# A change to a kernel

A Trainium2 kernel in Tile for eight cores. Each change is traced through the code before it is run; then its result is given, and at the end why.

## The inputs

From the reference program:

~~~python
D_MODEL = 1024
BATCH = 1
SEQ = 1024
DEPTH = 1
GRID_W = 64
CTX_LEN = 256
HEAD_DIM = 64
N_Q_HEADS = 12
N_KV_HEADS = 4
Q_PER_KV = N_Q_HEADS // N_KV_HEADS
ATTN_WIDTH = N_Q_HEADS * HEAD_DIM
KV_WIDTH = N_KV_HEADS * HEAD_DIM
N_FOURIER_GROUPS = 4
FOURIER_GROUP_DIM = 64
FOURIER_WIDTH = N_FOURIER_GROUPS * FOURIER_GROUP_DIM
MIX_WIDTH = FOURIER_WIDTH + ATTN_WIDTH
IN_WIDTH = FOURIER_WIDTH + ATTN_WIDTH + 2 * KV_WIDTH
Q_BLOCK = 128
ROPE_BASE = 10000.0
N_EXPERTS = 16
EC_CAPACITY_FACTOR = 2
D_EXPERT = 2048
N_MOD = 6
NORM_EPS = 1e-6
kernel_name = "hymba_fnet_gqa_ec_moe_dit"
_drawn_inputs = setup_float32
def setup_float32(seed: int = 0) -> dict:
    key = jax.random.key(0)
    ks = jax.random.split(key, 20)
    f32 = jnp.float32
    nrm = lambda k, shp, s: jax.random.normal(k, shp, f32) * s
    return {
        "x": nrm(ks[0], (BATCH, SEQ, D_MODEL), 1.0),
        "c": nrm(ks[1], (BATCH, D_MODEL), 1.0),
        "ctx": nrm(ks[2], (BATCH, CTX_LEN, D_MODEL), 1.0),
        "c_ctx": nrm(ks[3], (D_MODEL,), 1.0),
        "w_mod": nrm(ks[4], (DEPTH, D_MODEL, N_MOD * D_MODEL), 0.5 * D_MODEL ** -0.5),
        "b_mod": nrm(ks[5], (DEPTH, N_MOD * D_MODEL), 0.02),
        "norm_mix_g": 1.0 + nrm(ks[6], (DEPTH, D_MODEL), 0.1),
        "norm_ffn_g": 1.0 + nrm(ks[7], (DEPTH, D_MODEL), 0.1),
        "w_in": nrm(ks[8], (DEPTH, D_MODEL, IN_WIDTH), D_MODEL ** -0.5),
        "w_four": nrm(ks[9], (DEPTH, N_FOURIER_GROUPS, FOURIER_GROUP_DIM, FOURIER_GROUP_DIM), FOURIER_GROUP_DIM ** -0.5),
        "q_norm_g": 1.0 + nrm(ks[10], (DEPTH, HEAD_DIM), 0.1),
        "k_norm_g": 1.0 + nrm(ks[11], (DEPTH, HEAD_DIM), 0.1),
        "w_out": nrm(ks[12], (DEPTH, MIX_WIDTH, D_MODEL), MIX_WIDTH ** -0.5),
        "w_router": nrm(ks[13], (DEPTH, D_MODEL, N_EXPERTS), D_MODEL ** -0.5),
        "w_gate": nrm(ks[14], (DEPTH, N_EXPERTS, D_MODEL, D_EXPERT), D_MODEL ** -0.5),
        "w_up": nrm(ks[15], (DEPTH, N_EXPERTS, D_MODEL, D_EXPERT), D_MODEL ** -0.5),
        "w_down": nrm(ks[16], (DEPTH, N_EXPERTS, D_EXPERT, D_MODEL), D_EXPERT ** -0.5),
        "final_norm_g": 1.0 + nrm(ks[17], (D_MODEL,), 0.1),
    }
def setup_float32(seed=0):
    import zlib
    import numpy as np
    out = dict(_drawn_inputs(seed))
    spreads = {}
    factors = {'ctx': 8.0,
     'c_ctx': 3.504,
     'b_mod': 4.156,
     'norm_mix_g': 4.409,
     'norm_ffn_g': 3.05,
     'q_norm_g': 8.0,
     'k_norm_g': 8.0}
    for name, (base, spread) in spreads.items():
        noise = np.random.default_rng([zlib.crc32(name.encode()), seed]).standard_normal(out[name].shape)
        drawn = base * np.exp(spread * noise) if base else spread * noise
        out[name] = __import__('jax').numpy.asarray(drawn.astype(out[name].dtype))
    for name, factor in factors.items():
        out[name] = (out[name] * factor).astype(out[name].dtype)
    return out
def setup_inputs():
    return {k: jnp.asarray(v).astype(jnp.bfloat16) for k, v in setup_float32(0).items()}
~~~

## The kernel

This version passes the check below. Parts that the changes do not touch are left out, as marked.

~~~python
import numpy as np
import concourse.bass as bass
import concourse.tile as tile
from concourse import mybir
F32, F16, BF, I32 = mybir.dt.float32, mybir.dt.float16, mybir.dt.bfloat16, mybir.dt.int32
ALU = mybir.AluOpType
ACT = mybir.ActivationFunctionType
AX = mybir.AxisListType.X
GROUPS = [list(range(8))]
EPS = 1e-6
ALLAX = ("core_a", "core_b", "hbm")
def input_shard_spec():
    return {
        "c": (None, ALLAX),
        "c_ctx": (ALLAX,),
        "w_mod": (None, ALLAX, None),
        "w_four": (None, ("core_a", "core_b"), None, None),
        "w_gate": (None, ALLAX, None, None),
        "w_up": (None, ALLAX, None, None),
        "w_down": (None, ALLAX, None, None),
    }
def _rope_tables():
# ... lines 23 to 26 left out
    for ax, pos in ((0, t // 64), (1, t % 64)):
        ang = pos[:, None] * fr[None]
        o = 32 * ax
        c[:, o:o + 16] = np.cos(ang)
# ... lines 31 to 34 left out
def _bcast_dram(ap_row, n):
    return ap_row.partition_broadcast(n)
def kernel(tc, ins, outs):
    nc = tc.nc
    out = outs[0]
    V, S, P, T, SP = nc.vector, nc.scalar, nc.gpsimd, nc.tensor, nc.sync
    ident = np.eye(128)
    k = np.arange(128)
    m_, n_ = np.arange(1024)[:, None], np.arange(512)[None, :]
    ang = 2 * np.pi * ((m_ * n_) % 1024) / 1024.0
    ctab = np.concatenate([np.cos(ang) / 32, np.sin(ang) / 32], 1).astype(np.float16)
    a64 = 2 * np.pi * ((np.arange(64)[:, None] * np.arange(64)[None]) % 64) / 64.0
    cs64 = np.concatenate([np.cos(a64) / 8, -np.sin(a64) / 8], 1).astype(np.float16)
    sgn = np.stack([np.ones(128), 1.0 - 2.0 * (k & 1)]).astype(np.float32)[:, :, None]
    tok = 512 * (k[None, :, None] // 64) + 64 * np.arange(8)[:, None, None] + k[None, :, None] % 64
    tix = np.concatenate([np.full((8, 128, 16), -1024), np.broadcast_to(1023 - tok, (8, 128, 16))], 2).astype(np.int32)
    d_id32 = nc.inline_tensor(ident.astype(np.float32), name="c_id32")
    d_id16 = nc.inline_tensor(ident.astype(np.float16), name="c_id16")
    d_iota = nc.inline_tensor(np.tile(k[None], (128, 1)).astype(np.float16), name="c_iota")
# ... lines 54 to 65 left out
    with contextlib.ExitStack() as es:
        es.enter_context(with_ms)
        mp = es.enter_context(tc.tile_pool(name="m", bufs=1))
        tp = es.enter_context(tc.tile_pool(name="tmp", bufs=2))
        pp = es.enter_context(tc.tile_pool(name="ps", bufs=1, space=bass.MemoryType.PSUM))
        K = 1024
        def A(name, shape, dt, off):
            return mp.tile(shape, dt, name=name, offset=off)
        def big(nm):
            return pp.tile([128, 1024], F32, name=nm, tag="big", bufs=2)
        def big16(nm, dt):
            return pp.tile([128, 2048], dt, name=nm, tag="big", bufs=2)
        def sm(nm):
            return pp.tile([128, 512], F32, name=nm, tag="sm", bufs=4)
        def sm16(nm, dt):
            return pp.tile([128, 1024], dt, name=nm, tag="sm", bufs=4)
        cur = [160 * K]
        def PA(name, shape, dt):
            sz = int(np.prod(shape[1:])) * (4 if dt in (F32, I32) else 2)
            o = cur[0]
            cur[0] = o + (sz + 31) // 32 * 32
            return A(name, shape, dt, o)
        id32 = PA("id32", [128, 128], F32)
        id16 = PA("id16", [128, 128], F16)
        idbf = PA("idbf", [128, 128], BF)
        iota = PA("iota", [128, 128], F16)
        tixt = PA("tixt", [128, 32], I32)
        hid0 = PA("hid0", [128, 16, 128], BF)
# ... lines 94 to 96 left out
        h2all = PA("h2all", [128, 8, 1024], BF)
        affo = PA("affo", [128, 8, 4], F32)
        rnk = PA("rnk", [128, 2, 8], F32)
        ohT = PA("ohT", [128, 2, 1024], BF)
        xeT = PA("xeT", [128, 8, 256], BF)
# ... lines 102 to 107 left out
        def SMC(n):
            o = _sm[0]
            _sm[0] += n
            assert _sm[0] <= 256
            return small[:, o:o + n]
# ... lines 113 to 144 left out
        def after(ld, target):
            tc.add_manual_dep(ld.ins, target.ins.name, mybir.DependencyInfo(mybir.DependencyClass.Sync, mybir.DependencyReason.DATA), reason="order")
# ... lines 147 to 152 left out
        c2 = tp.tile([128, 2], BF, name="c2", tag="c2", bufs=1)
        S.dma_start(c2[:, 0:1], ins["c"][0, :].unsqueeze(1))
        S.dma_start(c2[:, 1:2], ins["c_ctx"][:].unsqueeze(1))
        bm24 = tp.tile([24, 128], BF, name="bm24", tag="bm24", bufs=1)
# ... lines 157 to 159 left out
        qkg = tp.tile([128, 2, 64], BF, name="qkg", tag="qkg", bufs=1)
# ... lines 161 to 176 left out
        def x_tile(t):
            pt = sm16(f"pxt{t}", BF)
            for kk in range(8):
                T.transpose(pt[:, 128 * kk:128 * kk + 128], x_sb[:, t, 128 * kk:128 * kk + 128], idbf[:])
            if t == 6:
                fst["pxt6"] = pt
                return
            if t == 0:
                fst['pxt0'] = pt
            else:
                V.tensor_copy(xT[:, :, 128 * t:128 * t + 128], pt[:].rearrange("p (k n) -> p k n", k=8))
        fst = {}
        def x_sq(t):
            junk = tp.tile([128, 1024], BF, name=f"junk{t}", tag="junk", bufs=2)
            S.activation(junk[:], x_sb[:, t, :], ACT.Square, accum_out=ss[:, t:t + 1])
        def x_rstd(a, b):
            S.activation(rstd[:, a:b], ss[:, a:b], ACT.Ln, scale=1.0 / 1024, bias=eps_t[:, 0:1])
            S.activation(rstd[:, a:b], rstd[:, a:b], ACT.Exp, scale=-0.5)
        cs = tp.tile([128, 2], F32, name="cs", tag="cs", bufs=1)
        S.activation(cs[:], c2[:], ACT.Exp, scale=-1.0)
        V.tensor_scalar(cs[:], cs[:], 1.0, None, ALU.add)
        V.reciprocal(cs[:], cs[:])
        V.tensor_tensor(cs[:], cs[:], c2[:], ALU.mult)
        c4 = tp.tile([128, 2, 2], F16, name="c4", tag="c4", bufs=1)
        V.tensor_copy(c4[:, 0, :], cs[:])
        V.tensor_tensor(c4[:, 1, :], cs[:], c4[:, 0, :], ALU.subtract)
        wz_ = []
        def warm0(n):
            pz = sm(f"pv{len(wz_)}")
            wz_.append(1)
            for _ in range(n):
                T.matmul(pz[:], idbf[:], wmod[:, 0:512], start=True, stop=True)
        warm0(3)
        pm = sm("pm")
        for b in range(16):
            T.matmul(pm[:, 4 * b:4 * b + 4], wmod[:, 128 * b:128 * b + 128], c4[:].rearrange("p a b -> p (a b)"), start=True, stop=True)
        part1 = tp.tile([128, 32], F32, name="part1", tag="part1", bufs=1)
        ipart1 = V.tensor_reduce(part1[:].rearrange("p (b c) -> p b c", c=2), pm[:, 0:64].rearrange("p (b h c) -> p b c h", h=2, c=2), axis=AX, op=ALU.add)
# ... lines 215 to 218 left out
        V.tensor_copy(gq[:, 0, 0, :], qkg[:, 0, :])
        V.tensor_scalar(gq[:, 1, 0, :], qkg[:, 1, :], 8.0, None, ALU.mult)
        gv = gq[:].rearrange("p k s (a f j) -> p k s a f j", a=2, f=2)
        for kq in range(2):
# ... lines 223 to 237 left out
        cs64t = tp.tile([64, 128], F16, name="cs64t", tag="cs64t", bufs=1)
        w4 = tp.tile([64, 64], BF, name="w4", tag="w4", bufs=1)
        sg = SMC(1)
        bm40 = tp.tile([40, 128], BF, name="bm40", tag="bm40", bufs=1)
        wrb = tp.tile([128, 8, 16], BF, name="wrb", tag="wrb", bufs=1)
# ... lines 243 to 247 left out
        SP.dma_start(wrb[:], ins["w_router"][0].rearrange("(k p) e -> p k e", p=128))
        SP.dma_start(iota[:], d_iota[:, :])
        SP.dma_start(tixt[:], d_tix[bass.ds(pid, 1), :, :].rearrange("a p n -> (a p) n"))
        SP.dma_start(gfin[:], _bcast_dram(ins["final_norm_g"][:], 128))
        Wg = [[None] * 4 for _ in range(2)]
        Wu = [[None] * 4 for _ in range(2)]
        Wd = [[None] * 4 for _ in range(2)]
        def load_gu(e, which, q, off):
            src = ins["w_gate" if which == 0 else "w_up"]
            t = A(f"w{which}_{e}_{q}", [128, 8, 512], BF, off)
            i = SP.dma_start(t[:], src[0, e].rearrange("(k p) f -> p k f", p=128)[:, :, 512 * q:512 * q + 512])
            (Wg if which == 0 else Wu)[e][q] = t
            return i
        def load_d(e, q, off):
            t = A(f"wd_{e}_{q}", [128, 4, 1024], BF, off)
            i = SP.dma_start(t[:], ins["w_down"][0, e].rearrange("(k p) d -> p k d", p=128)[:, 4 * q:4 * q + 4, :])
            Wd[e][q] = t
            return i
# ... lines 266 to 270 left out
        bcol = tp.tile([128, 24], F32, name="bcol", tag="bcol", bufs=1)
        V.tensor_copy(bcol[:], pb[:, 0:24])
        mcol = tp.tile([128, 16, 2], F32, name="mcolm", tag="mcolm", bufs=1)
        V.tensor_reduce(mcol[:], mod1[:].rearrange("p r (b c) -> p b c r", c=2), axis=AX, op=ALU.add)
        V.tensor_tensor(mcol[:], mcol[:], bcol[:, 0:16].unsqueeze(2).broadcast_to([128, 16, 2]), ALU.add)
        acol = tp.tile([128, 8, 2], F32, name="acol", tag="acol", bufs=1)
        V.scalar_tensor_tensor(acol[:], mcol[:, 8:16, :], 1.0, bcol[:, 16:24].unsqueeze(2).broadcast_to([128, 8, 2]), ALU.add, ALU.mult)
        sh4 = tp.tile([128, 8, 2, 2], F16, name="sh4", tag="sh4", bufs=1)
        V.tensor_copy(sh4[:, :, 0, :], mcol[:, 0:8, :])
        imcol = V.tensor_tensor(sh4[:, :, 1, :], mcol[:, 0:8, :], sh4[:, :, 0, :], ALU.subtract)
        pw = sm("pw")
        for kk in range(8):
            T.matmul(pw[0:4, 0:384], sh4[:, kk].rearrange("p a b -> p (a b)"), win[:, kk, :], start=kk == 0, stop=kk == 7)
        for kk in range(8):
            S.activation(whi[:, kk, 0:256], win[:, kk, 0:256], ACT.Copy, scale=acol[:, kk, 0:1])
            V.scalar_tensor_tensor(wlo[:, kk, :], win[:, kk, 0:256], acol[:, kk, 0:1], whi[:, kk, 0:256], ALU.mult, ALU.subtract)
            if kk < 4:
                P.tensor_scalar(whi[:, kk, 256:384], win[:, kk, 256:384], acol[:, kk, 0:1], None, ALU.mult)
        for kk in range(4, 8):
            V.tensor_scalar(whi[:, kk, 256:384], win[:, kk, 256:384], acol[:, kk, 0:1], None, ALU.mult)
        S.copy(xT[:, :, 0:128], fst['pxt0'][:].rearrange('p (k n) -> p k n', k=8))
        S.copy(shw4[:], pw[0:4, 0:384])
# ... lines 293 to 299 left out
        def tabs(i2):
            for tab, s_ in ((tabS, 1), (tabC, 0)):
                P.tensor_tensor(tab[:, 2 * i2:2 * i2 + 2, 3, :], rope[:, 2 * i2:2 * i2 + 2, 64 * s_:64 * s_ + 64], gq[:, 1, s_, :].unsqueeze(1).broadcast_to([128, 2, 64]), ALU.mult)
                for t in range(2 * i2, 2 * i2 + 2):
                    P.tensor_tensor(tab[:, t, 0:3, :], rope[:, t:t + 1, 64 * s_:64 * s_ + 64].broadcast_to([128, 3, 64]), gq[:, 0, s_:s_ + 1, :].broadcast_to([128, 3, 64]), ALU.mult)
        tabs(0)
        win3 = win[:].rearrange("p k (a b) -> p k a b", b=128)
        for kk in range(8):
            P.tensor_scalar(whc[:, kk, :].rearrange("p (a b) -> p a b", a=2), win3[:, kk, 1:3, 64:128], acol[:, kk, 1:2], None, ALU.mult)
        def qkv(t):
            own, ctx = t < 4, t >= 8
            ps = sm(f"qkv{t}")
            for kk in range(8):
                xt = xT[:, kk, 128 * t:128 * t + 128]
                if ctx:
                    T.matmul(ps[:, 0:128], xt, whc[:, kk, :], start=kk == 0, stop=False)
                    T.matmul(ps[:, 0:64], xt, wlc[:, kk, :], start=False, stop=kk == 7)
                else:
                    c0 = 0 if own else 192
                    T.matmul(ps[:, c0:384], xt, whi[:, kk, c0:384], start=kk == 0, stop=False)
                    T.matmul(ps[:, c0:256], xt, wlo[:, kk, c0:256], start=False, stop=kk == 7)
            return ps
        ps0 = qkv(0)
        pw2 = big("pw2")
        T.matmul(pw2[:, 0:384], sel_t[:, 0:128], shw4[:], start=True, stop=True)
        T.matmul(pw2[:, 512:576], sel_t[:, 128:256], shw4[:, 192:256], start=True, stop=True)
        T.matmul(pw2[:, 576:640], sel_t[:, 128:256], shw4[:, 320:384], start=True, stop=True)
        S.copy(shw[:, 0:384], pw2[:, 0:384])
        S.copy(shw[:, 384:512], pw2[:, 512:640])
        def qev(t, ps):
            own, ctx = t < 4, t >= 8
            rs = rstd[:, t:t + 1]
            if own:
                V.scalar_tensor_tensor(qk[:, t, :], ps[:, 0:256], rs, shw[:, 0:256], ALU.mult, ALU.add)
            elif ctx:
                V.scalar_tensor_tensor(kraw[:, t - 4, :], ps[:, 0:64], rs, shw[:, 384:448], ALU.mult, ALU.add)
                V.scalar_tensor_tensor(vf[:, t, 64:128], ps[:, 64:128], rs, shw[:, 448:512], ALU.mult, ALU.add)
            else:
                V.scalar_tensor_tensor(kraw[:, t - 4, :], ps[:, 192:256], rs, shw[:, 192:256], ALU.mult, ALU.add)
            if not ctx:
                V.scalar_tensor_tensor(vf[:, t, 0:128], ps[:, 256:384], rs, shw[:, 256:384], ALU.mult, ALU.add)
        hss = [tp.tile([128, 8], F32, name=f"hs{i}", tag="hs", bufs=5) for i in range(5)]
        def rope_norm1(i, src, C, S_, n):
            N = 64 * n
            hs = hss[i]
            co = 128 * max(i - 2, 0)
            sq = sqb[:, i % 2 if i < 2 else 0, co:co + N]
            S.activation(sq, src, ACT.Square)
            t1 = t1b[:, i % 2 if i < 2 else 0, co:co + N]
            P.tensor_tensor(t1, src, C, ALU.mult)
            t2 = t2b[:, 128 * max(i - 2, 0):128 * max(i - 2, 0) + N]
            def vw(a):
                return a.rearrange("p (m f j) -> p m f j", f=2, j=16)
# ... lines 353 to 355 left out
        def rope_norm1b(hs, sq, n):
            V.tensor_reduce(hs[:, 0:n], sq.rearrange("p (h d) -> p h d", d=64), axis=AX, op=ALU.add)
            S.activation(hs[:, 0:n], hs[:, 0:n], ACT.Ln, bias=eps_t[:, 1:2])
            S.activation(hs[:, 0:n], hs[:, 0:n], ACT.Exp, scale=-0.5)
        def rope_norm2(i, n):
            N = 64 * n
            co = 128 * max(i - 2, 0)
            hs, t1, t2 = hss[i], t1b[:, i % 2 if i < 2 else 0, co:co + N], t2b[:, co:co + N]
            V.tensor_tensor(t1, t1, t2, ALU.add)
            t13 = t1.rearrange("p (h d) -> p h d", d=64)
            V.tensor_tensor(t13, t13, hs[:, 0:n].unsqueeze(2).broadcast_to([128, n, 64]), ALU.mult)
            return t13
        def fl(ap):
            names = " ".join("abcdef"[:len(ap.shape) - 1])
            return ap.rearrange(f"p {names} -> p ({names})")
        def own1(i):
            return rope_norm1(i, fl(qk[:, 2 * i:2 * i + 2]), fl(tabC[:, 2 * i:2 * i + 2]), fl(tabS[:, 2 * i:2 * i + 2]), 8)
        def own2(i):
            t4 = rope_norm2(i, 8).rearrange("p (t h) d -> p t h d", h=4)
            for u in range(2):
                t = 2 * i + u
                S.copy(rxo[:, t, :, 0:64], t4[:, u])
                P.tensor_copy(rxo[:, t, 3, 65:128], t4[:, u, 3, 0:63])
                P.tensor_tensor(rxo[:, t, 0:3, 65:128], t4[:, u, 0:3, 0:63], rxo[:, t, 0:3, 0:63], ALU.subtract)
        def own3(i):
            pq = big16(f"pq{i}", F16)
            for u in range(2):
                for hd in range(4):
                    T.transpose(pq[:, 256 * hd + 128 * u:256 * hd + 128 * u + 128], rxo[:, 2 * i + u, hd, :], id16[:])
            S.copy(kTo[:, 256 * i:256 * i + 256], pq[:, 768:1024])
            if i:
                own3b(i, pq)
            return pq
        def own3b(i, pq):
            S.copy(qT[:, :, 256 * i:256 * i + 256], pq[:, 0:768].rearrange("p (h n) -> p h n", h=3))
        KG = [(0, 2), (2, 4), (4, 6)]
        def oth1(g):
            a, b = KG[g]
            return rope_norm1(2 + g, fl(kraw[:, a:b]), fl(tabCo[:, a:b]), fl(tabSo[:, a:b]), b - a)
        def oth2(g):
            a, b = KG[g]
            t13 = rope_norm2(2 + g, b - a)
            S.copy(rxk[:, a:b, 0:64], t13)
            P.tensor_copy(rxk[:, a:b, 65:128], t13[:, :, 0:63])
        def oth3(g):
            a, b = KG[g]
            pq = (sm16 if g == 1 else big16)(f"pqo{g}", F16)
            for u in range(a, b):
                T.transpose(pq[:, 128 * (u - a):128 * (u - a) + 128], rxk[:, u, :], id16[:])
            S.copy(kTx[:, 128 * a:128 * b], pq[:, 0:128 * (b - a)])
        def kTs(j):
            return kTo[:, 128 * j:128 * j + 128] if j < 4 else kTx[:, 128 * j - 512:128 * j - 384]
        Mcs = tp.tile([64, 128], F16, name="Mcs", tag="Mcs", bufs=1)
        def fourier_t():
            pM = sm("pM")
            T.matmul(pM[0:64, 0:64], cs64t[:, 0:64], w4[:], start=True, stop=True)
            T.matmul(pM[0:64, 64:128], cs64t[:, 64:128], w4[:], start=True, stop=True)
            pf = sm16("pf", F16)
            for t in range(8):
                T.transpose(pf[0:64, 128 * t:128 * t + 128], vf[:, t, 0:64], id16[:])
            fst["pf"] = pf
            fst["pM"] = pM
        def fourier_c():
            S.copy(Mcs[:], fst["pM"][0:64, 0:128])
            S.copy(fT[:], fst["pf"][0:64, :])
        def fourier_prep2():
            for u in range(2):
                pfc = sm(f"pfc{u}")
                for t in range(4 * u, 4 * u + 4):
                    T.matmul(pfc[:, 128 * (t - 4 * u):128 * (t - 4 * u) + 128], fT[:, 128 * t:128 * t + 128], Mcs[:], start=True, stop=True)
                S.activation(fcs[:, 4 * u:4 * u + 4, :].rearrange("p t n -> p (t n)"), pfc[:], ACT.Copy, scale=sg)
        o_tok = A("o_tok", [128, 4, 256], F16, 100 * K)
        w_out = ins["w_out"][0]
        ct = A("ct", [128, 8, 1024], F16, 16 * K)
        def mod2_mm():
            pm2 = sm("pm2")
            for b in range(32):
                T.matmul(pm2[:, 2 * b:2 * b + 2], wmod[:, 2048 + 128 * b:2176 + 128 * b], c4[:, :, 0], start=True, stop=True)
            fst['pm2'] = pm2
        def mod2_red():
            pm2 = fst['pm2']
            part2 = tp.tile([128, 32], F32, name="part2", tag="part2", bufs=1)
            V.tensor_reduce(part2[:], pm2[:, 0:64].rearrange("p (b h) -> p b h", h=2), axis=AX, op=ALU.add)
            fst["part2"] = part2
        def mod2_ag():
            part2 = fst["part2"]
            with tc.collective(replica_groups=GROUPS, shared_outs=[mod2p[:]], sems=1, stream=f"s2") as cc:
                inc = cc.remote_dma_broadcast_einops(mod2p[:], part2[:], remote_sem=cc.sems[0], repeat="R p f -> S p R f")
                cc.wait_inc(cc.sems[0], inc, acquire=[mod2p[:]])
        mqs = [tp.tile([128, 2, 4], F32, name=f"mq{hd}", tag="mq", bufs=3) for hd in range(3)]
        PTs, pos = {}, {}
        def warm(n):
            pz = sm(f"pz{len(wz_)}")
            wz_.append(1)
            for _ in range(n):
                T.matmul(pz[:], idbf[:], gfin[:, 0:512], start=True, stop=True)
        def q1(t):
            qev(t, qkv(t))
# ... lines 454 to 468 left out
        for kk in range(8):
            V.scalar_tensor_tensor(wlc[:, kk, :], win[:, kk, 192:256], acol[:, kk, 1:2], whc[:, kk, 0:64], ALU.mult, ALU.subtract)
        x_tile(8)
        x_tile(9)
# ... lines 473 to 482 left out
        bcol2 = tp.tile([128, 40], F32, name="bcol2", tag="bcol2", bufs=1)
        V.tensor_copy(bcol2[:], pb2[:, 0:40])
        mcol2 = tp.tile([128, 32], F32, name="mcol2", tag="mcol2", bufs=1)
# ... lines 486 to 493 left out
        onesb = tp.tile([128, 2], BF, name="onesb", tag="onesb", bufs=1)
        V.memset(onesb[:, 0:1], 1.0)
        V.memset(onesb[:, 1:2], 0.5)
        q1(3)
        x_tile(4)
# ... lines 499 to 527 left out
        def max_qt(hd, qt):
            mq = mqs[hd]
            pa = big(f"pa{hd}_{qt}")
            if qt < 4:
                qs = qT[:, hd, 128 * qt:128 * qt + 128]
                T.matmul(pa[:, 0:512], qs, kTo[:], start=True, stop=True)
                T.matmul(pa[:, 512:768], qs, kTx[:, 512:768], start=True, stop=True)
                T.matmul(pa[:, 768:1024], qs, kTx[:, 0:256], start=True, stop=True)
                V.tensor_reduce(mq[:, 0, qt:qt + 1], pa[:], axis=AX, op=ALU.max)
            else:
                for u in range(4):
                    T.matmul(pa[:, 256 * u:256 * u + 256], qT[:, hd, 128 * u:128 * u + 128], kTx[:, 256:512], start=True, stop=True)
                V.tensor_reduce(mq[:, 1, :], pa[:].rearrange("p (q n) -> p q n", q=4), axis=AX, op=ALU.max)
        mns = [tp.tile([128, 4], F16, name=f"mn{hd}", tag="mn", bufs=3) for hd in range(3)]
        def max_fin1(hd):
            V.tensor_reduce(mns[hd][:], mqs[hd][:].rearrange("p a q -> p q a"), axis=AX, op=ALU.max, negate=True)
        def max_fin2(hd):
            pmr = sm(f"pmr{hd}")
            for qt in range(4):
                T.matmul(pmr[64:65, 128 * qt:128 * qt + 128], mns[hd][:, qt:qt + 1], id16[:], start=True, stop=True)
            S.copy(qT[64:65, hd, :], pmr[64:65, :])
        def st_tile(hd, j):
            if j == 0:
                PTs[hd] = A(f"PT{hd}", [128, 10, 512], F16, 64 * K + 10 * K * (hd % 2))
            pS = sm(f"pS{hd}_{j}")
            T.matmul(pS[:], kTs(j), qT[:, hd, :], start=True, stop=True)
            S.activation(PTs[hd][:, j, :], pS[:], ACT.Exp)
        def pv(hd, half):
            po = sm(f"po{hd}_{half}")
            for u in range(2):
                qt = 2 * half + u
                for kt in range(10):
                    T.matmul(po[:, 65 * u:65 * u + 65], PTs[hd][:, kt, 128 * qt:128 * qt + 128], vf[:, kt, 64:129], start=kt == 0, stop=kt == 9)
            return hd, 2 * half, 2, po
        def pv2(kts):
            if 0 in kts:
                pos[2] = big("po2")
            for kt in kts:
                for qt in range(4):
                    T.matmul(pos[2][:, 65 * qt:65 * qt + 65], PTs[2][:, kt, 128 * qt:128 * qt + 128], vf[:, kt, 64:129], start=kt == 0 and qt == 0, stop=kt == 9, skip_group_check=True)
        def evict(hd, q0, n, po):
            po4 = po[:, 0:65 * n].rearrange("p (q n) -> p q n", n=65)
            rc = tp.tile([128, 4, 1], F32, name=f"rc{hd}_{q0}", tag="rc", bufs=2)
            V.reciprocal(rc[:, 0:n], po4[:, :, 64:65])
            V.tensor_tensor(o_tok[:, q0:q0 + n, 64 * hd:64 * hd + 64], po4[:, :, 0:64], rc[:, 0:n].broadcast_to([128, n, 64]), ALU.mult)
        def fourier(bs):
            if 0 in bs:
                fst["py"] = sm("py")
            py = fst["py"]
            for b in bs:
                for a in range(8):
                    for u in range(2):
                        T.matmul(py[:, 64 * b:64 * b + 64], ct[:, a, 512 * u + 128 * b:512 * u + 128 * b + 128], fcs[:, a, 64 * u:64 * u + 64], start=(a == 0 and u == 0), stop=(a == 7 and u == 1))
        def fourier_ev():
            S.activation(o_tok[:, :, 192:256], fst["py"][:, 0:256].rearrange("p (b n) -> p b n", b=4), ACT.Copy, scale=sg)
        exs = [A(f"ex{c}", [128, 8, 64], F16, 120 * K + 1024 * c) for c in range(2)]
        mixT = [A(f"mixT{c}", [128, 8, 64], F16, 122 * K + 1024 * c) for c in range(2)]
        def send_o(c):
            ex, mx = exs[c], mixT[c]
            px = (sm16, big16)[c](f"px{c}", F16)
            for qt in range(4):
                T.transpose(px[:, 128 * qt:128 * qt + 128], o_tok[:, qt, 128 * c:128 * c + 128], id16[:])
            V.tensor_copy(ex[:].rearrange("p s j -> p (s j)"), px[:, 0:512])
            with tc.collective(replica_groups=GROUPS, shared_outs=[mx[:]], sems=1, stream=f"o{c}") as cc:
                inc = cc.remote_dma_broadcast_einops(mx[:], ex[:], remote_sem=cc.sems[0], rearrange="R p S j -> S p R j")
                cc.wait_inc(cc.sems[0], inc, acquire=[mx[:]])
        ob_ = {}
        def outproj(c, ds=range(8)):
            if c == 0 and 0 in ds:
                ob_["pO"] = [sm(f"pO{u}") for u in range(4)]
            for d in ds:
                for g in range(4):
                    ob_["i"] = T.matmul(ob_["pO"][d // 2][:, 128 * (d % 2):128 * (d % 2) + 128], wo[:, 2 * g + c, 128 * d:128 * d + 128], mixT[c][:, 2 * g:2 * g + 2, :].rearrange("p r j -> p (r j)"), start=(c == 0 and g == 0 and d % 2 == 0), stop=(c == 1 and g == 3), skip_group_check=True)
        def load_wo():
            wqv = w_out[256:1024, :].rearrange("(g r) d -> r g d", r=192)
            wo4 = wo[:].rearrange("p (g c) d -> p g c d", c=2)
            SP.dma_start(wo4[:, :, 0, :], wqv[0:128])
            SP.dma_start(wo4[0:64, :, 1, :], wqv[128:192])
            SP.dma_start(wo4[64:128, :, 1, :], w_out[0:256, :].rearrange("(g r) d -> r g d", r=64))
        def load_w0(q):
            load_gu(0, 0, q, 16 * K * q)
            load_gu(0, 1, q, 16 * K * q + 8 * K)
# ... lines 610 to 664 left out
        wr = tp.tile([128, 8, 16], F32, name="wr", tag="wr", bufs=1)
        wA = tp.tile([128, 8, 16], F32, name="wA", tag="wA", bufs=1)
# ... lines 667 to 673 left out
        st_tile(1, 9)
        psw = sm("psw")
        for kk in range(8):
            T.matmul(psw[0:1, 0:16], sh2c[:, kk:kk + 1], wr[:, kk, :], start=kk == 0, stop=kk == 7)
        shr = A("shr", [1, 16], F32, 125 * K)
        S.copy(shr[:], psw[0:1, 0:16])
        one1 = A("one1", [1, 128], F32, 124 * K)
        P.memset(one1[:], 1.0)
        for j in range(3):
            st_tile(2, j)
        pva = pv(1, 0)
        evict(*pva)
        psw2 = sm("psw2")
        T.matmul(psw2[:, 0:16], one1[:], shr[:], start=True, stop=True)
        shwr = SMC(16)
        S.copy(shwr, psw2[:, 0:16])
        st_tile(2, 3)
        st_tile(2, 4)
        pva = pv(1, 1)
        evict(*pva)
        st_tile(2, 5)
        send_o(0)
        st_tile(2, 6)
        pv2((0, 1, 2, 3))
        st_tile(2, 7)
        pv2((4, 5))
        st_tile(2, 8)
        pv2((6,))
        st_tile(2, 9)
        pv2((7, 8, 9))
        evict(2, 0, 4, pos[2])
        outproj(0, range(3))
        send_o(1)
        outproj(0, range(3, 5))
        after(load_gu(1, 0, 0, 64 * K), ob_["i"])
        outproj(0, range(5, 8))
        x1T = A("x1T", [128, 8, 128], F32, 128 * K)
        sqT = A("sqT", [128, 8, 128], BF, 136 * K)
        xna = A("xna", [128, 512], BF, 142336)
        xnb = A("xnb", [128, 512], BF, 142336 + 1024)
        pL, pQ = big("pL"), big("pQ")
        def mix(d):
            V.scalar_tensor_tensor(x1T[:, d, :], ob_["pO"][d // 2][:, 128 * (d % 2):128 * (d % 2) + 128], g1c[:, d:d + 1], xoT[:, d, :], ALU.mult, ALU.add)
            S.activation(sqT[:, d, :], x1T[:, d, :], ACT.Square)
        def route(d):
            T.matmul(pL[:, 0:16], x1T[:, d, :], wA[:, d, :], start=d == 0, stop=d == 7)
        def sumsq(d):
            T.matmul(pQ[:, 0:1], sqT[:, d, :], onesb[:, 0:1], start=d == 0, stop=d == 7)
        for d in range(0, 6, 2):
            outproj(1, (d, d + 1))
            mix(d)
            mix(d + 1)
        sumsq(0)
        route(0)
        outproj(1, (6,))
        sumsq(1)
        route(1)
        outproj(1, (7,))
        mix(6)
        mix(7)
        route(2)
        sumsq(2)
        route(3)
        sumsq(3)
        route(4)
        sumsq(4)
        sumsq(5)
        route(5)
        sumsq(6)
        sumsq(7)
        s2 = SMC(1)
        S.activation(s2, pQ[:, 0:1], ACT.Ln, scale=1.0 / 1024, bias=eps_t[:, 0:1])
        route(6)
        route(7)
        px1h = [sm("px1a"), sm("px1b")]
        for d in range(8):
            T.transpose(px1h[d // 4][:, 128 * (d % 4):128 * (d % 4) + 128], x1T[:, d, :], id32[:])
        S.activation(s2, s2, ACT.Exp, scale=-0.5)
        lm = SMC(2)
        lg = SMC(16)
        V.scalar_tensor_tensor(lg, pL[:, 0:16], s2, shwr, ALU.mult, ALU.add)
        aff = tp.tile([128, 8, 4], F32, name="aff", tag="aff", bufs=1)
        V.tensor_reduce(lm[:, 0:1], lg, axis=AX, op=ALU.max, negate=True)
        S.activation(lg, lg, ACT.Exp, bias=lm[:, 0:1], accum_out=lm[:, 1:2])
        S.activation(xnb[:], px1h[1][:], ACT.Copy, scale=s2)
        V.reciprocal(lm[:, 1:2], lm[:, 1:2])
        lg3 = lg.rearrange("p (s f) -> p s f", f=2)
        P.tensor_scalar(aff[:, :, 2:4], lg3, lm[:, 1:2], None, ALU.mult)
        kf = SMC(16)
        V.tensor_scalar(kf, lg, lm[:, 1:2], 1e-30, ALU.mult, ALU.max)
        ki = kf.bitcast(I32)
        V.tensor_tensor(ki, ki, tixt[:, 0:16], ALU.bitwise_and)
        V.tensor_tensor(aff[:, :, 0:2].bitcast(I32), ki.rearrange("p (s f) -> p s f", f=2), tixt[:, 16:32].rearrange("p (s f) -> p s f", f=2), ALU.bitwise_or)
        V.tensor_scalar(xna[:], px1h[0][:], s2, None, ALU.mult)
        with tc.collective(replica_groups=GROUPS, shared_outs=[affo[:]], sems=1, stream=f"s4") as cc:
            inc = cc.remote_dma_broadcast_einops(affo[:], aff[:], remote_sem=cc.sems[0], rearrange="R p S f -> S p R f")
            cc.wait_inc(cc.sems[0], inc, acquire=[affo[:]])
        for u in range(2):
            S.copy(x1[:, 512 * u:512 * u + 512], px1h[u][:])
        for u in range(2):
            hv = h2all[:, :, 512 * u:512 * u + 512]
            with tc.collective(replica_groups=GROUPS, shared_outs=[hv], sems=1, stream=f"s5{u}") as cch:
                inch = cch.remote_dma_broadcast_einops(hv, (xna, xnb)[u][:], remote_sem=cch.sems[0], repeat="R p f -> S p R f")
                cch.wait_inc(cch.sems[0], inch, acquire=[hv])
        pzr = sm("pzr")
        for _ in range(4):
            T.matmul(pzr[:], idbf[:], gfin[:, 0:512], start=True, stop=True)
        oneh = A("oneh", [128, 8, 2, 128], BF, 156 * K)
        iaff = V.tensor_copy(rnk[:, 0, :].unsqueeze(2), affo[:, :, 0:1])
        aff2 = tp.tile([128, 8, 2, 2], BF, name="aff2", tag="aff2", bufs=1)
        gat = SMC(2)
        rsum = SMC(16)
        kc = SMC(8)
        cmpi = {}
        for b in range(8):
            P.memset(kc[:, b:b + 1], 1023.0 - 128 * b)
        def rank_rows(e):
            if e == 0:
                pBh = [sm("pB0a"), sm("pB0b")]
            else:
                pB = big(f"pB{e}")
            for r in range(8):
                T.transpose(pBh[r // 4][:, 128 * (r % 4):128 * (r % 4) + 128] if e == 0 else pB[:, 128 * r:128 * r + 128], affo[:, r, e:e + 1].broadcast_to([128, 128]), id32[:])
            rowb = A(f"rowb{e}", [128, 1024], F32, (148 + 4 * e) * K)
            if e == 0:
                S.copy(rowb[:, 0:512], pBh[0][:])
                V.tensor_copy(rowb[:, 512:1024], pBh[1][:])
            else:
                S.copy(rowb[:], pB[:])
            return rowb
        def rank_cmp(e, rowb, ts=range(8)):
            Ms = {}
            for t in ts:
                M = A(f"M{e}_{t}", [128, 1024], BF, (128 + 2 * t if t < 5 else 132 + 2 * t) * K)
                if e == 0 and t < 3:
                    S.activation(M[:, 128 * t:1024], rowb[:, 128 * t:1024], ACT.Sign, scale=-1.0, bias=affo[:, t, e:e + 1], accum_out=rsum[:, t:t + 1])
                elif e == 0:
                    cmpi[t] = V.tensor_scalar(M[:, 384:1024], rowb[:, 384:1024], affo[:, t, e:e + 1], None, ALU.is_lt)
                else:
                    V.tensor_scalar(M[:, 128 * t:1024], rowb[:, 128 * t:1024], affo[:, t, e:e + 1], 0.0, ALU.is_lt, ALU.add, accum_out=rsum[:, 8 + t:9 + t])
                Ms[t] = M
            if e == 0:
                V.tensor_scalar(rnk[:, 0, 0:3], rsum[:, 0:3], -0.5, 511.5, ALU.mult, ALU.add)
            else:
                V.tensor_tensor(rnk[:, 1, :], kc, rsum[:, 8:16], ALU.subtract)
            return Ms
        def rank_cnt(e, Ms):
            pk = sm(f"pk{e}")
            if e == 0:
                pz0 = sm("pz0_")
            mms = [(t, i) for t in ([3, 0, 4, 5, 1, 6, 7, 2] if e == 0 else range(8)) for i in (range(max(t + 1, 1) if t < 3 or e else 3, 8))]
            prev = None
            for n, (t, i) in enumerate(mms):
                if e == 0 and t != prev:
                    T.matmul(pz0[:], idbf[:], gfin[:, 0:512], start=True, stop=True)
                prev = t
                T.matmul(pk[:, i:i + 1], Ms[t][:, 128 * i:128 * i + 128], onesb[:, 1:2] if e == 0 and t < 3 else onesb[:, 0:1], start=n == 0, stop=n == len(mms) - 1, skip_group_check=True)
            if e == 0:
                for n in range(2):
                    T.matmul(pz0[:], idbf[:], gfin[:, 0:512], start=True, stop=True)
                V.tensor_scalar(rnk[:, 0, 3:8], pk[:, 3:8], 192.0, None, ALU.add)
                V.tensor_tensor(rnk[:, 0, 1:3], pk[:, 1:3], rnk[:, 0, 1:3], ALU.add)
            else:
                V.tensor_tensor(rnk[:, 1, 1:8], pk[:, 1:8], rnk[:, 1, 1:8], ALU.add)
            for t in range(8):
                V.tensor_scalar(oneh[:, t, e, :], iota[:], rnk[:, e, t:t + 1], None, ALU.is_equal)
        def dispatch(e):
            for hf in range(4):
                pD = sm(f"pD{e}_{hf}")
                for d in range(2):
                    for t in range(8):
                        dd = 2 * hf + d
                        T.matmul(pD[:, 128 * d:128 * d + 128], h2all[:, t, 128 * dd:128 * dd + 128], oneh[:, t, e, :], start=t == 0, stop=t == 7)
                for d in range(2):
                    dd = 2 * hf + d
                    if d:
                        S.activation(xeT[:, dd, 128 * e:128 * e + 128], pD[:, 128 * d:128 * d + 128], ACT.Identity, scale=A2c[:, dd:dd + 1], bias=sh2c[:, dd:dd + 1])
                    else:
                        V.tensor_scalar(xeT[:, dd, 128 * e:128 * e + 128], pD[:, 128 * d:128 * d + 128], A2c[:, dd:dd + 1], sh2c[:, dd:dd + 1], ALU.mult, ALU.add)
        def finish_route(e):
            pgt = sm(f"pgt{e}")
            for t in range(8):
                T.matmul(pgt[:, 0:2], oneh[:, t, e, :], aff2[:, t, :, e], start=t == 0, stop=t == 7)
            V.tensor_reduce(gat[:, e:e + 1], pgt[:, 0:2], axis=AX, op=ALU.add)
            pg = sm16(f"poh{e}", BF)
            for t in range(8):
                T.transpose(pg[:, 128 * t:128 * t + 128], oneh[:, t, e, :], idbf[:])
            V.tensor_copy(ohT[:, e, :], pg[:])
        hidT = [None, None]
        def gate_up(e, q):
            if q == 0:
                hidT[e] = hid0 if e == 0 else A("hidT1", [128, 16, 128], BF, h2o)
            pG = sm(f"pG{e}_{q}")
            pU = big(f"pU{e}_{q}")
            for f in range(4):
                for kk in range(8):
                    T.matmul(pG[:, 128 * f:128 * f + 128], Wg[e][q][:, kk, 128 * f:128 * f + 128], xeT[:, kk, 128 * e:128 * e + 128], start=kk == 0, stop=kk == 7)
            for f in range(4):
                for kk in range(8):
                    T.matmul(pU[:, 128 * f:128 * f + 128], Wu[e][q][:, kk, 128 * f:128 * f + 128], xeT[:, kk, 128 * e:128 * e + 128], start=kk == 0, stop=kk == 7)
            sg_t = tp.tile([128, 512], F32, name=f"sg{e}_{q}", tag="junk", bufs=2)
            S.activation(sg_t[:], pG[:], ACT.Silu)
            V.tensor_tensor(hidT[e][:, 4 * q:4 * q + 4, :].rearrange("p f s -> p (f s)"), sg_t[:], pU[:, 0:512], ALU.mult)
        rb0 = rank_rows(0)
        M0 = rank_cmp(0, rb0)
        for q in range(4):
            if q:
                load_gu(1, 0, q, 64 * K + 16 * K * q)
            i1 = load_gu(1, 1, q, 64 * K + 16 * K * q + 8 * K)
            if q == 0:
                after(i1, cmpi[7])
        V.tensor_copy(aff2[:, :, 0, :], affo[:, :, 2:4])
        V.tensor_tensor(aff2[:, :, 1, :], affo[:, :, 2:4], aff2[:, :, 0, :], ALU.subtract)
        g2r = A("g2r", [128, 1024], F16, xoff)
        pg2 = [sm(f"pg2{u}") for u in range(2)]
        rb1 = rank_rows(1)
        for kk in range(8):
            T.transpose(pg2[kk // 4][:, 128 * (kk % 4):128 * (kk % 4) + 128], g2c[:, kk:kk + 1].broadcast_to([128, 128]), id32[:])
        for u in range(2):
            S.copy(g2r[:, 512 * u:512 * u + 512], pg2[u][:])
        rank_cnt(0, M0)
        dispatch(0)
        M1 = rank_cmp(1, rb1)
        gate_up(0, 0)
        gate_up(0, 1)
        rank_cnt(1, M1)
        gate_up(0, 2)
        dispatch(1)
        gate_up(0, 3)
        for q in range(4):
            load_d(0, q, 128 * K + 8 * K * q)
        for e in range(2):
            finish_route(e)
        for q in range(4):
            load_d(1, q, 8 * K * q)
        for q in range(4):
            gate_up(1, q)
        ye = A("ye", [128, 2, 1024], BF, 64 * K)
        zall = A("zall", [128, 8, 1024], BF, 68 * K)
        rall = A("rall", [128, 8], F32, 86 * K)
        x2 = A("x2", [128, 1024], F32, 88 * K)
        zm = A("zm", [128, 1024], BF, 92 * K)
        oall = A("oall", [128, 8, 1024], BF, 96 * K)
        CH = [(0, 256), (256, 256), (512, 256), (768, 128), (896, 128)]
        fs = SMC(6)
        nh_ = SMC(1)
        P.memset(nh_, -0.5)
        rcv = {}
        def down(ci, es=(0, 1)):
            o, w = CH[ci]
            for e in es:
                pY = sm(f"pY{ci}_{e}")
                for f in range(16):
                    T.matmul(pY[:, 0:w], hidT[e][:, f, :], Wd[e][f // 4][:, f % 4, o:o + w], start=f == 0, stop=f == 15)
                S.activation(ye[:, e, o:o + w], pY[:, 0:w], ACT.Copy, scale=gat[:, e:e + 1])
        def combine(ci, act=False):
            o, w = CH[ci]
            po_ = 32 * K + o * 16
            part = A(f"part{ci}", [128, 8, w], BF, po_)
            recv = A(f"recv{ci}", [128, 8, w], BF, po_ + 16 * K)
            n = 512 // w
            for r0 in range(0, 8, n):
                pC = sm(f"pC{ci}_{r0}")
                for r in range(r0, r0 + n):
                    for e in range(2):
                        T.matmul(pC[:, w * (r - r0):w * (r - r0) + w], ohT[:, e, 128 * r:128 * r + 128], ye[:, e, o:o + w], start=e == 0, stop=e == 1)
                (S.copy if act or (r0 // n) % 2 else V.tensor_copy)(part[:, r0:r0 + n, :].rearrange("p r w -> p (r w)"), pC[:, 0:n * w])
            with tc.collective(replica_groups=GROUPS, shared_outs=[recv[:]], sems=1, stream=f"r{ci}") as cc:
                inc = cc.remote_dma_broadcast_einops(recv[:], part[:], remote_sem=cc.sems[0], rearrange="R p S f -> S p R f")
                cc.wait_inc(cc.sems[0], inc, acquire=[recv[:]])
            rcv[ci] = recv
        def square(ci):
            o, w = CH[ci]
            junk = tp.tile([128, 512], BF, name=f"junkC{ci}", tag="junk", bufs=2)
            S.activation(junk[:, 0:w], x2[:, o:o + w], ACT.Square, accum_out=fs[:, ci:ci + 1])
        ysum = {}
        def settle_sum(ci):
            o, w = CH[ci]
            if ci < 2:
                acc4 = A(f"acc4{ci}", [128, 4, 256], F32, 112 * K)
                rc_ = rcv[ci]
                V.tensor_tensor(acc4[:], rc_[:, 0:4, :], rc_[:, 4:8, :], ALU.add)
                V.tensor_tensor(acc4[:, 0:2], acc4[:, 0:2], acc4[:, 2:4], ALU.add)
                V.tensor_tensor(acc4[:, 0], acc4[:, 0], acc4[:, 1], ALU.add)
                ysum[ci] = acc4[:, 0, :]
            else:
                pA = big(f"pA{ci}")
                for r in range(8):
                    T.matmul(pA[:, 0:w], idbf[:], rcv[ci][:, r, :], start=r == 0, stop=r == 7)
                ysum[ci] = pA[:, 0:w]
        def settle_post(ci):
            o, w = CH[ci]
            V.tensor_tensor(x2[:, o:o + w], ysum[ci], g2r[:, o:o + w], ALU.mult)
            V.tensor_tensor(x2[:, o:o + w], x2[:, o:o + w], x1[:, o:o + w], ALU.add)
            V.tensor_tensor(zm[:, o:o + w], x2[:, o:o + w], gfin[:, o:o + w], ALU.mult)
            square(ci)
        def settle(ci):
            settle_sum(ci)
            settle_post(ci)
        def send_z(o, wz):
            with tc.collective(replica_groups=GROUPS, shared_outs=[zall[:, :, o:o + wz]], sems=1, stream=f"z{o}") as cc:
                inc = cc.remote_dma_broadcast_einops(zall[:, :, o:o + wz], zm[:, o:o + wz], remote_sem=cc.sems[0], repeat="R p f -> S p R f")
                cc.wait_inc(cc.sems[0], inc, acquire=[zall[:, :, o:o + wz]])
        down(0)
        down(1, (0,))
        combine(0)
        down(1, (1,))
        down(2, (0,))
        combine(1, act=True)
        settle(0)
        send_z(0, 256)
        down(2, (1,))
        down(3, (0,))
        combine(2, act=True)
        settle_sum(1)
        down(3, (1,))
        down(4, (0,))
        settle_post(1)
        send_z(256, 256)
        combine(3)
        down(4, (1,))
        settle_sum(2)
        combine(4)
        settle_post(2)
        send_z(512, 256)
        settle(3)
        settle(4)
        send_z(768, 256)
        V.tensor_reduce(fs[:, 5:6], fs[:, 0:5], axis=AX, op=ALU.add)
        V.tensor_scalar(fs[:, 5:6], fs[:, 5:6], 1.0 / 1024, EPS, ALU.mult, ALU.add)
        P.tensor_tensor(fs[:, 5:6], fs[:, 5:6], nh_, ALU.pow)
        with tc.collective(replica_groups=GROUPS, shared_outs=[rall[:]], sems=1, stream="rst") as cc:
            inc = cc.remote_dma_broadcast_einops(rall[:].unsqueeze(2), fs[:, 5:6], remote_sem=cc.sems[0], repeat="R p f -> S p R f")
            cc.wait_inc(cc.sems[0], inc, acquire=[rall[:]])
        for r in range(8):
            V.tensor_scalar(oall[:, r, :], zall[:, r, :], rall[:, r:r + 1], None, ALU.mult)
            if r < 2:
                SP.dma_start(out[0, 64 * r:64 * (r + 1), :], oall[0:64, r, :])
            if r % 2:
                for h_ in ((0, 1) if r > 1 else (1,)):
                    SP.dma_start(out[0, 512 * h_ + 64 * (r - 1):512 * h_ + 64 * (r + 1), :].rearrange("(r j) d -> j r d", j=64), oall[64 * h_:64 * h_ + 64, r - 1:r + 1, :])
~~~

## The check

Each version is built for the chip and then run in the instruction-level simulator with its race detector on. The run must end, and the outputs must be finite and agree with the reference within bounds. A version can fail by a data race, a semaphore race, a deadlock, NaN or inf, wrong values, a read of memory that it has not written, or a refusal by the build. The simulator fills memory that was never written with NaN and refuses most reads of bytes that still belong to an earlier tile. Tile gives a tile its slot at its first write; tiles of one tag take their slots in the order in which the code first writes them, while other ready work may be reordered; a deadlock over slots is found when the kernel is built. The race detector takes semaphore waits and drains, with what follows from them, as order. Queue order serves between TensorE's matmuls and transposes, except in the row-tile case below; on another engine it does not order a compute instruction's write after an earlier compute instruction's read, whatever the distance. It also counts as data races, when nothing orders them, two engines on one PSUM bank and 32-partition quadrant, reads included; two matmuls from different row tiles of one tiling mode into one bank and quadrant; and two Pool instructions in which different Q7 cores both read or both write the same 16 partitions, the cores being counted from each operand's start partition. A wait on an engine's compute instruction covers its earlier compute instructions. Most reads of SBUF or PSUM bytes last written under another tensor's name are refused, padding included.

## Change 1, to the kernel above

~~~diff
--- before.py
+++ after.py
@@ -786,7 +786,7 @@
         kc = SMC(8)
         cmpi = {}
         for b in range(8):
-            P.memset(kc[:, b:b + 1], 1023.0 - 128 * b)
+            V.memset(kc[:, b:b + 1], 1023.0 - 128 * b)
         def rank_rows(e):
             if e == 0:
                 pBh = [sm("pB0a"), sm("pB0b")]
@@ -805,7 +805,9 @@
             Ms = {}
             for t in ts:
                 M = A(f"M{e}_{t}", [128, 1024], BF, (128 + 2 * t if t < 5 else 132 + 2 * t) * K)
-                if e == 0 and t < 3:
+                if e == 0 and t == 2:
+                    P.tensor_scalar(M[:, 256:1024], rowb[:, 256:1024], affo[:, t, e:e + 1], 0.0, ALU.is_lt, ALU.add, accum_out=rsum[:, t:t + 1])
+                elif e == 0 and t < 2:
                     S.activation(M[:, 128 * t:1024], rowb[:, 128 * t:1024], ACT.Sign, scale=-1.0, bias=affo[:, t, e:e + 1], accum_out=rsum[:, t:t + 1])
                 elif e == 0:
                     cmpi[t] = V.tensor_scalar(M[:, 384:1024], rowb[:, 384:1024], affo[:, t, e:e + 1], None, ALU.is_lt)
@@ -813,7 +815,8 @@
                     V.tensor_scalar(M[:, 128 * t:1024], rowb[:, 128 * t:1024], affo[:, t, e:e + 1], 0.0, ALU.is_lt, ALU.add, accum_out=rsum[:, 8 + t:9 + t])
                 Ms[t] = M
             if e == 0:
-                V.tensor_scalar(rnk[:, 0, 0:3], rsum[:, 0:3], -0.5, 511.5, ALU.mult, ALU.add)
+                V.tensor_scalar(rnk[:, 0, 0:2], rsum[:, 0:2], -0.5, 511.5, ALU.mult, ALU.add)
+                V.tensor_scalar(rnk[:, 0, 2:3], rsum[:, 2:3], -1.0, 895.0, ALU.mult, ALU.add)
             else:
                 V.tensor_tensor(rnk[:, 1, :], kc, rsum[:, 8:16], ALU.subtract)
             return Ms
@@ -821,22 +824,22 @@
             pk = sm(f"pk{e}")
             if e == 0:
                 pz0 = sm("pz0_")
-            mms = [(t, i) for t in ([3, 0, 4, 5, 1, 6, 7, 2] if e == 0 else range(8)) for i in (range(max(t + 1, 1) if t < 3 or e else 3, 8))]
+            mms = [(t, i) for t in ([3, 0, 4, 2, 5, 6, 1, 7] if e == 0 else range(8)) for i in (range(max(t + 1, 1) if t < 3 or e else 3, 8))]
             prev = None
             for n, (t, i) in enumerate(mms):
                 if e == 0 and t != prev:
                     T.matmul(pz0[:], idbf[:], gfin[:, 0:512], start=True, stop=True)
                 prev = t
-                T.matmul(pk[:, i:i + 1], Ms[t][:, 128 * i:128 * i + 128], onesb[:, 1:2] if e == 0 and t < 3 else onesb[:, 0:1], start=n == 0, stop=n == len(mms) - 1, skip_group_check=True)
+                T.matmul(pk[:, i:i + 1], Ms[t][:, 128 * i:128 * i + 128], onesb[:, 1:2] if e == 0 and t < 2 else onesb[:, 0:1], start=n == 0, stop=n == len(mms) - 1, skip_group_check=True)
             if e == 0:
                 for n in range(2):
                     T.matmul(pz0[:], idbf[:], gfin[:, 0:512], start=True, stop=True)
-                V.tensor_scalar(rnk[:, 0, 3:8], pk[:, 3:8], 192.0, None, ALU.add)
+                V.tensor_scalar(rnk[:, 0, 3:8], pk[:, 3:8], 128.0, None, ALU.add)
                 V.tensor_tensor(rnk[:, 0, 1:3], pk[:, 1:3], rnk[:, 0, 1:3], ALU.add)
             else:
                 V.tensor_tensor(rnk[:, 1, 1:8], pk[:, 1:8], rnk[:, 1, 1:8], ALU.add)
             for t in range(8):
-                V.tensor_scalar(oneh[:, t, e, :], iota[:], rnk[:, e, t:t + 1], None, ALU.is_equal)
+                (P if e == 0 and t % 4 == 3 else V).tensor_scalar(oneh[:, t, e, :], iota[:], rnk[:, e, t:t + 1], None, ALU.is_equal)
         def dispatch(e):
             for hf in range(4):
                 pD = sm(f"pD{e}_{hf}")
@@ -882,8 +885,6 @@
             i1 = load_gu(1, 1, q, 64 * K + 16 * K * q + 8 * K)
             if q == 0:
                 after(i1, cmpi[7])
-        V.tensor_copy(aff2[:, :, 0, :], affo[:, :, 2:4])
-        V.tensor_tensor(aff2[:, :, 1, :], affo[:, :, 2:4], aff2[:, :, 0, :], ALU.subtract)
         g2r = A("g2r", [128, 1024], F16, xoff)
         pg2 = [sm(f"pg2{u}") for u in range(2)]
         rb1 = rank_rows(1)
@@ -892,6 +893,8 @@
         for u in range(2):
             S.copy(g2r[:, 512 * u:512 * u + 512], pg2[u][:])
         rank_cnt(0, M0)
+        V.tensor_copy(aff2[:, :, 0, :], affo[:, :, 2:4])
+        V.tensor_tensor(aff2[:, :, 1, :], affo[:, :, 2:4], aff2[:, :, 0, :], ALU.subtract)
         dispatch(0)
         M1 = rank_cmp(1, rb1)
         gate_up(0, 0)
~~~

### Trace

**Step 1. The diff, hunk by hunk.**
- Hunk 1: the eight `kc` memsets move from Pool to Vector; `kc` is eight fp32 columns of `small`.
- Hunk 2: `M0_2` goes from a ScalarE Sign to a Pool `is_lt` with `accum_out=rsum[:, 2:3]`.
- Hunk 3: `rnk[:, 0, 0:3]` splits into 0:2 (-0.5, 511.5) and 2:3 (-1.0, 895.0).
- Hunk 4: matmul order in `rank_cnt`, weight 0.5 only for t < 2, constant 192 to 128, and `oneh` t = 3 and 7 of e = 0 on Pool.
- Hunks 5 and 6: the two `aff2` writes move from before `g2r` to after `rank_cnt(0, M0)`.

**Step 2. `kc`.** The values are unchanged: 1023, 895, ... 127. The only printed reader is `V.tensor_tensor(rnk[:, 1, :], kc, rsum[:, 8:16], ALU.subtract)` in `rank_cmp(1, rb1)`. Writer and reader now share Vector. The Trainium skill warns that queue order alone does not make a Vector read-after-write safe, but Tile derives the wait from the recorded accesses. The write covers all eight columns before the read.

**Step 3. What the rank was before.** With N = 1024 - 128t columns, a Sign row sum is less - greater, with the own column 0, so greater = (N - 1 - sum)/2. For t = 0 this is 511.5 - sum/2. For t = 1 it is 447.5 - sum/2, plus 64 + pk/2-weighted for block 0, giving 511.5 again. For t = 2 it is 383.5 + 128 = 511.5. Rows 3 to 7 had three Sign blocks: 3 × 64 = 192. The old constants agree with this reading.

**Step 4. The new t = 2 row.** Does `895.0 - rsum[2]` give the rank? M is 1 where row < own, over columns 256 to 1023, so N = 768. The accumulator holds the number less, and greater within the span = 767 - count. Blocks 0 and 1 remain Sign and are added as pk with weight 0.5, each needing 64. 767 + 128 = 895, as written. For t = 0 and 1 the Sign formula stays, at 511.5.

**Step 5. Rows 3 to 7.** Block 2 now contributes `is_lt` ones: summed over its 128 tokens p, row_j < aff_p counts the greater ones directly, at weight 1. The code's `onesb[:, 1:2] if e == 0 and t < 2 else onesb[:, 0:1]` gives t = 2 weight 1.0. Two Sign blocks remain: 2 × 64 = 128, matching the new constant. Fractions: 0.5 × sums plus 511.5 - sum/2 come out whole, because every Sign is odd except the own column. BF16 holds 0, 1, -1 and 0.5 exactly, and the sums accumulate in fp32.

**Step 6. Ties.** Sign gives 0 for a tie and `is_lt` gives 0, which would differ. The keys have their low bits replaced through `bitwise_and` with -1024 and `bitwise_or` with 1023 - token, so the keys of one expert are distinct over 1024 tokens. Mixing the two comparisons is then consistent.

**Step 7. The matmul list.** Order 3, 0, 4, 2, 5, 6, 1, 7. First trip: t = 3, i = 3..7, with n = 0 carrying `start=True` on column 3, which clears the bank's bits. Then t = 0 has i = 1..7; columns 1 and 2 find clear bits and overwrite, while 3..7 add. t = 2 has i = 3..7, reading M columns 384 to 1023, inside the written 256 to 1023. t = 1 has i = 2..7. Last: t = 7, i = 7, with stop. The count is 5·5 + 7 + 6 + 5 = 43 as before. Column 0 is never read from pk; readers take `pk[:, 3:8]` and `pk[:, 1:3]`. The warm matmuls go to `pz0`, a separate tile with its own bank, so their start clears nothing of pk. All eight Ms are built before this call.

**Step 8. Order on the Pool compare.** It reads `rowb`, written half by ScalarE and half by Vector, and `affo`, delivered by the collective. Both are tile accesses that Tile turns into waits. It writes `M0_2` at 132K, 2 KiB, between `M0_1` (130K) and `M0_3` (134K). Does the accumulator column collide with ScalarE? ScalarE writes columns 0 and 1 and Pool writes column 2: separate bytes. `rnk[:, 0, 2:3]` reads column 2 on Vector after the Pool write, a tracked dependency. `M1_2` later takes 132K on Vector; its allocation follows the release of `M0_2`, which covers Pool's write and the matmul reads. No cycle arises: `rank_cnt(0)` needs nothing from M1.

**Step 9. Operands on Pool.** All of `M`, `rowb`, `affo`, `rsum`, `iota`, `rnk` and `oneh` are in SBUF, so the no-PSUM rule holds. Scalars are [128,1] fp32. Every operand starts at partition 0, so each Q7 core keeps its own 16 partitions. Is `accum_out` allowed on a Pool tensor_scalar? The Vector form for e = 1 uses the same op pair, 0.0 and add. The Trainium skill describes accumulator outputs for VectorE and ScalarE and does not say either way for GpSimd. No printed line settles this, so it stays as the residual build risk, of kind H. If accepted, the output is fp32, so low-precision accumulation does not arise.

**Step 10. `oneh` on Pool.** For e = 0, t = 3 and 7 go to Pool. It reads `rnk[:, 0, 3]` and `[7]`, written by `V.tensor_scalar(rnk[:, 0, 3:8], ...)`; that cross-engine edge is tracked. The output is BF 0 or 1. The slices are disjoint from Vector's, and `dispatch(0)` reads all eight t, so it waits on both engines. `finish_route(0)` reads them later too. Vector's e = 1 slices are other bytes.

**Step 11. `aff2`.** Outside the two moved writes, its only printed readers are the matmuls in `finish_route`, after `dispatch(1)`. Both writes stay before them, in the order high part, then residual. Tag `aff2` is not shared by any printed tile, and `affo` is not rewritten in the printed lines. `cmpi[7]` is still a Vector instruction and exists, since t = 7 takes the `elif e == 0` branch, so `after(i1, cmpi[7])` holds.

**Step 12. Weighing.** The arithmetic closes at 895, 128 and weight 1, and no unordered access was found. The riskiest new access is Pool's write of `rsum[:, 2:3]` beside ScalarE's columns, closed by the disjoint slice and the tracked read in `rnk[:, 0, 2:3]`. The accumulator output on Pool is the one open point of legality. The forecast is a pass, with a build refusal as the main alternative.

Verdict before the run: it passes the check (chance of passing: 70 in 100).

### Result

The version was refused by the build.

~~~text
AssertionError: tensor_scalar on nc.gpsimd: accum_out (TensorScalarCacheReduce) is a Vector-engine-only form (neuron-cc: NCC_IBIR766); use nc.vector.tensor_scalar
~~~

## Trying a fix

Step 9 named this risk. The `tensor_scalar on nc.gpsimd` in the message is the new `P.tensor_scalar` for t = 2, whose `accum_out=rsum[:, 2:3]` is the Vector-only form. The compare can stay on Pool; column 2 needs its count from a Vector reduction. No other printed Pool line accumulates.

~~~diff
--- before.py
+++ after.py
@@ -807,5 +807,5 @@
                 M = A(f"M{e}_{t}", [128, 1024], BF, (128 + 2 * t if t < 5 else 132 + 2 * t) * K)
                 if e == 0 and t == 2:
-                    P.tensor_scalar(M[:, 256:1024], rowb[:, 256:1024], affo[:, t, e:e + 1], 0.0, ALU.is_lt, ALU.add, accum_out=rsum[:, t:t + 1])
+                    P.tensor_scalar(M[:, 256:1024], rowb[:, 256:1024], affo[:, t, e:e + 1], None, ALU.is_lt)
                 elif e == 0 and t < 2:
                     S.activation(M[:, 128 * t:1024], rowb[:, 128 * t:1024], ACT.Sign, scale=-1.0, bias=affo[:, t, e:e + 1], accum_out=rsum[:, t:t + 1])
@@ -817,4 +817,5 @@
             if e == 0:
                 V.tensor_scalar(rnk[:, 0, 0:2], rsum[:, 0:2], -0.5, 511.5, ALU.mult, ALU.add)
+                V.tensor_reduce(rsum[:, 2:3], Ms[2][:, 256:1024], axis=AX, op=ALU.add)
                 V.tensor_scalar(rnk[:, 0, 2:3], rsum[:, 2:3], -1.0, 895.0, ALU.mult, ALU.add)
             else:
~~~

The Pool line becomes a plain compare, and the Vector reduction sums its 768 zeros and ones into fp32, at most 767 and exact, so 895 still holds. Tile tracks the read of `M0_2` and the write of column 2; no tile is added. The remaining risk is a further build rule on Pool compares, in this line or in `oneh`, or a fault that the refusal hid. Both look less likely than a pass. Chance of passing: 82 in 100.

The patched version passed the check.

The run confirms that the build accepts the Pool compare without an accumulator and that the outputs agree with the reference; the patched version was not run on a chip. The patch cures the fault. It gives up the fused count: Vector gains a reduction over 768 columns, which waits for Pool. The compare could instead go to Vector with its `accum_out`. No hunk was tested alone.

## Why change 1 failed

The build accepts a `tensor_scalar` with `accum_out` on Vector only; the rule comes from the message. The kernel before the change kept to it: its printed `accum_out` uses are on `S.activation` or, for e = 1, on `V.tensor_scalar`, while the printed `P.tensor_scalar` lines have no accumulator. The t = 2 count was formed by the ScalarE Sign.

The trace in hindsight. Step 9 is the place. It asked the right question, "Is `accum_out` allowed on a Pool tensor_scalar?", then offered "The Vector form for e = 1 uses the same op pair", which says nothing about Pool. It kept a refusal as the residual risk, yet step 12 ranked a pass first.

The printed code pointed the other way. No printed `P.` instruction of the passing kernel carries `accum_out`, so the change introduced a form with no printed precedent on that engine. That should have weighed towards a build refusal.

The constants 895 and 128 and the 43 matmuls of step 7 recount correctly, and the patched version passed with both constants in place.

To carry over. When a change moves work to a Pool `tensor_scalar`, check the exact form, not just the operation and operand memory: with `accum_out` the builder accepts it on Vector only.
